# A change to a kernel

A Trainium2 kernel in Tile for eight cores. Each change is traced through the code before it is run; then its result is given, and at the end why.

## The inputs

From the reference program:

~~~python
D_MODEL = 2048
BATCH = 1
SEQ = 256
DEPTH = 1
MIX_WIDTH = D_MODEL
GROUP_WIDTH = MIX_WIDTH // 4
HEAD_DIM = 128
N_HEADS_PER_MIXER = GROUP_WIDTH // HEAD_DIM
CHUNK = 128
SHORT_CONV = 3
CONFORMER_CONV = 31
POOL_WINDOWS = (2, 4, 8, 16)
POOL_GROUP = GROUP_WIDTH // len(POOL_WINDOWS)
D_FF = ((8 * D_MODEL // 3 + 255) // 256) * 256
PLE_DIM = 256
EPS = 1e-6
A_COLS = 2 * GROUP_WIDTH
B_COLS = 3 * GROUP_WIDTH
C_COLS = 2 * GROUP_WIDTH
D_COLS = GROUP_WIDTH
IN_COLS = A_COLS + B_COLS + C_COLS + D_COLS
kernel_name = "hybrid_sgu_conv_conformer_pool_trunk"
_drawn_inputs = setup_float32
def setup_float32(seed: int = 0) -> dict:
    key = jax.random.key(0)
    ks = jax.random.split(key, 24)
    f = jnp.float32
    L, D, G, H, hd = DEPTH, D_MODEL, GROUP_WIDTH, N_HEADS_PER_MIXER, HEAD_DIM
    nrm = lambda k, shape, scale: jax.random.normal(k, shape, f) * scale
    gain = lambda k, shape: 1.0 + 0.05 * jax.random.normal(k, shape, f)
    return {
        "x": jax.random.normal(ks[0], (BATCH, SEQ, D), f),
        "p": jax.random.normal(ks[1], (DEPTH, BATCH, SEQ, PLE_DIM), f),
        "norm_mix_g": gain(ks[2], (L, D)),
        "w_in": nrm(ks[3], (L, D, IN_COLS), D ** -0.5),
        "sgu_ln_g": gain(ks[4], (L, H, hd)),
        "sgu_ln_b": nrm(ks[5], (L, H, hd), 0.02),
        "sgu_w": nrm(ks[6], (L, H, CHUNK, CHUNK), CHUNK ** -0.5),
        "sgu_b": gain(ks[7], (L, H, CHUNK)),
        "sc_conv_w": nrm(ks[8], (L, SHORT_CONV, G), SHORT_CONV ** -0.5),
        "cf_conv_w": nrm(ks[9], (L, CONFORMER_CONV, G), CONFORMER_CONV ** -0.5),
        "cf_conv_b": nrm(ks[10], (L, G), 0.02),
        "cf_ln_g": gain(ks[11], (L, G)),
        "cf_ln_b": nrm(ks[12], (L, G), 0.02),
        "pool_w": nrm(ks[13], (L, len(POOL_WINDOWS), POOL_GROUP, POOL_GROUP), POOL_GROUP ** -0.5),
        "pool_scale": 0.5 + 0.1 * jax.random.normal(ks[14], (L, G), f),
        "w_out": nrm(ks[15], (L, MIX_WIDTH, D), MIX_WIDTH ** -0.5),
        "norm_ffn_g": gain(ks[16], (L, D)),
        "w_gate": nrm(ks[17], (L, D, D_FF), D ** -0.5),
        "w_up": nrm(ks[18], (L, D, D_FF), D ** -0.5),
        "w_down": nrm(ks[19], (L, D_FF, D), D_FF ** -0.5),
        "norm_ple_g": gain(ks[20], (L, D)),
        "w_ple_gate": nrm(ks[21], (L, D, D), D ** -0.5),
        "w_ple_proj": nrm(ks[22], (L, PLE_DIM, D), PLE_DIM ** -0.5),
        "final_norm_g": gain(ks[23], (D,)),
    }
def setup_float32(seed=0):
    import zlib
    import numpy as np
    out = dict(_drawn_inputs(seed))
    spreads = {}
    factors = {'sgu_ln_g': 5.978,
     'sgu_ln_b': 28.433,
     'sgu_b': 4.227,
     'cf_conv_b': 5.047,
     'cf_ln_g': 3.636,
     'cf_ln_b': 8.0,
     'norm_ple_g': 34.316,
     'pool_scale': 3.359,
     'norm_ffn_g': 3.495}
    for name, (base, spread) in spreads.items():
        noise = np.random.default_rng([zlib.crc32(name.encode()), seed]).standard_normal(out[name].shape)
        drawn = base * np.exp(spread * noise) if base else spread * noise
        out[name] = __import__('jax').numpy.asarray(drawn.astype(out[name].dtype))
    for name, factor in factors.items():
        out[name] = (out[name] * factor).astype(out[name].dtype)
    return out
def setup_inputs():
    return {k: jnp.asarray(v).astype(jnp.bfloat16) for k, v in setup_float32(0).items()}
~~~

## The kernel

This version passes the check below.

~~~python
import concourse.bass as bass
from concourse import mybir
from concourse.masks import make_identity
ALL = ("core_a", "core_b", "hbm")
AB = ("core_a", "core_b")
BF = mybir.dt.bfloat16
F32 = mybir.dt.float32
ACT = mybir.ActivationFunctionType
ALU = mybir.AluOpType
ET = mybir.EngineType
EPS = 1e-6
D = 2048
SQD = float(D) ** 0.5
GROUPS = [list(range(8))]
def input_shard_spec():
    return {
        "w_in": (None, None, ALL),
        "w_out": (None, None, ALL),
        "w_gate": (None, None, ALL),
        "w_up": (None, None, ALL),
        "w_down": (None, ALL, None),
        "w_ple_gate": (None, None, ALL),
        "w_ple_proj": (None, None, ALL),
        "sgu_ln_g": (None, AB, None),
        "sgu_ln_b": (None, AB, None),
        "sgu_w": (None, AB, None, None),
        "sgu_b": (None, AB, None),
        "sc_conv_w": (None, None, AB),
        "cf_conv_w": (None, None, AB),
        "cf_conv_b": (None, AB),
        "cf_ln_g": (None, AB),
        "cf_ln_b": (None, AB),
        "pool_w": (None, AB, None, None),
        "pool_scale": (None, AB),
        "norm_ffn_g": (None, ALL),
        "norm_ple_g": (None, ALL),
        "final_norm_g": (ALL,),
    }
def kernel(tc, ins, outs):
    with tc.manual_schedule(engines={ET.PE, ET.Pool, ET.SP, ET.DVE, ET.Activation}):
        body(tc, ins, outs)
def body(tc, ins, outs):
    nc = tc.nc
    out = outs[0]
    SYNC = mybir.DependencyInfo(mybir.DependencyClass.Sync, mybir.DependencyReason.DATA)
    with tc.sbuf_pool(name="sb", bufs=1) as sb, tc.psum_pool(name="ps", bufs=1) as ps:
        def T(shape, dt, name, tag=None):
            return sb.tile(shape, dt, name=name, tag=tag or name)
        def big():
            return ps.tile([128, 512], F32, name="big", tag="big", bufs=4)
        def sm():
            return ps.tile([128, 512], F32, name="sm", tag="sm", bufs=4)
        zr = T([128, 8, 160], BF, "zr")
        cst = T([128, 8, 6], F32, "cst")
        obd = T([128, 8, 256], BF, "obd")
        oa = T([128, 8, 128], BF, "oa")
        o2 = T([128, 8, 128], BF, "o2")
        y10 = [T([128, 8, 128], BF, f"y10_{j}") for j in range(2)]
        y11 = T([128, 8, 256], BF, "y11")
        s1t = [T([128, 9, 1], F32, f"s1_{n}") for n in range(2)]
        pr0 = T([128, 8, 256], BF, "pr0")
        pr1 = [T([128, 8, 128], BF, f"pr1_{j}") for j in range(2)]
        y20 = T([128, 8, 256], BF, "y20")
        y21 = [T([128, 8, 128], BF, f"y21_{j}") for j in range(2)]
        s2t = [T([128, 9, 1], F32, f"s2_{n}") for n in range(2)]
        fo = [[T([128, 8, 128], BF, f"fo_{n}{j}") for j in range(2)] for n in range(2)]
        s3t = [T([128, 9, 2], F32, f"s3_{n}") for n in range(2)]
        s1, s2, s3 = ([t[:, 0:8] for t in ts] for ts in (s1t, s2t, s3t))
        shared = [zr, cst, obd, oa, o2, pr0, y20, y11] + y10 + s1 + pr1 + y21 + s2 + fo[0] + fo[1] + s3
        with tc.collective(replica_groups=GROUPS, shared_outs=[t[:] for t in shared], sems=24) as cc:
            sem_i = [0]
            def bcast(dst, src, **kw):
                s = cc.sems[sem_i[0]]
                sem_i[0] += 1
                inc = cc.remote_dma_broadcast_einops(dst[:], src, remote_sem=s, **kw)
                cc.wait_inc(s, inc, acquire=[dst[:]])
                return cc.last_trigger
            GATHER = "R p c -> S p R c"
            onesb = T([128, 128], BF, "onesb")
            nc.vector.memset(onesb[:], 1.0)
            ident = T([128, 128], BF, "ident")
            make_identity(nc, ident[:])
            wq = []
            def wload(dst, src, after=None, deep=None):
                i = nc.sync.dma_start(out=dst, in_=src)
                if deep and len(wq) >= deep:
                    tc.add_manual_dep(i.ins, wq[-deep].ins.name, SYNC, reason="pace")
                if after is not None:
                    tc.add_manual_dep(i.ins, after.ins.name, SYNC, reason="gate")
                wq.append(i)
            x = ins["x"][0]
            xs = T([128, 2, D], BF, "xs")
            gm = T([16, 128], BF, "gm")
            nc.scalar.dma_start(out=gm[:], in_=ins["norm_mix_g"][0].rearrange("(k p) -> k p", p=128))
            wload(xs[:, 0, :], x[0:128, :])
            w_in = T([128, 16, 512], BF, "w_in")
            win = ins["w_in"][0].rearrange("(k p) c -> p k c", p=128)
            for q in range(4):
                wload(w_in[:, 4 * q:4 * q + 4, :], win[:, 4 * q:4 * q + 4, :], deep=3)
                if q == 0:
                    wload(xs[:, 1, :], x[128:256, :])
            junk = T([128, D], BF, "junk")
            nc.scalar.activation(junk[:, 0:1], onesb[:, 0:1], ACT.Gelu_apprx_tanh)
            stk = T([34, 128], BF, "stk")
            stv = T([8, 128], BF, "stv")
            nc.scalar.dma_start(out=stk[0:31, :], in_=ins["cf_conv_w"][0])
            nc.scalar.dma_start(out=stk[31:34, :], in_=ins["sc_conv_w"][0])
            sguw = T([128, 128], BF, "sguw")
            nc.scalar.dma_start(out=sguw[:], in_=ins["sgu_w"][0, 0])
            poolw = T([128, 128], BF, "poolw")
            nc.scalar.dma_start(out=poolw[:], in_=ins["pool_w"][0, 0])
            def sload(dst, src):
                nc.gpsimd.dma_start(out=dst, in_=src)
            sload(stv[0:1, :], ins["sgu_ln_g"][0])
            sload(stv[1:2, :], ins["cf_ln_g"][:, :])
            sload(stv[2:3, :], ins["cf_ln_b"][:, :])
            sload(stv[3:4, :], ins["pool_scale"][:, :])
            sload(stv[4:6, :], ins["norm_ffn_g"][0].rearrange("(k p) -> k p", p=128))
            sload(stv[6:8, :], ins["norm_ple_g"][0].rearrange("(k p) -> k p", p=128))
            sgulb = T([1, 128], BF, "sgulb")
            sload(sgulb[:], ins["sgu_ln_b"][0])
            sgub = T([1, 128], BF, "sgub")
            sload(sgub[:], ins["sgu_b"][0])
            cfb = T([1, 128], BF, "cfb")
            sload(cfb[:], ins["cf_conv_b"][:, :])
            pid_sp = nc.sync.partition_id()
            xo = T([128, 2, 256], BF, "xo")
            wload(xo[:], x[:, bass.ds(pid_sp * 256, 256)].rearrange("(n p) c -> p n c", p=128))
            w_out = T([128, 16, 256], BF, "w_out")
            wo = ins["w_out"][0].rearrange("(k p) c -> p k c", p=128)
            pn = T([128, 2, 256], BF, "pn")
            wload(pn[:], ins["p"][0, 0].rearrange("(n p) c -> p n c", p=128))
            wproj = T([128, 2, 256], BF, "wproj")
            wload(wproj[:], ins["w_ple_proj"][0].rearrange("(k p) c -> p k c", p=128))
            for q in (3, 2, 1):
                wload(w_out[:, 4 * q:4 * q + 4, :], wo[:, 4 * q:4 * q + 4, :])
            wgu = {g: T([128, 16, 512], BF, f"wgu{g}") for g in range(3)}
            wg = ins["w_gate"][0].rearrange("(k p) c -> p k c", p=128)
            wu = ins["w_up"][0].rearrange("(k p) c -> p k c", p=128)
            ORDER = (2, 0, 1)
            later = [(w_out[:, 0:4, :], wo[:, 0:4, :])]
            for g in ORDER:
                cs = slice(448, 704) if g == 2 else slice(256 * g, 256 * g + 256)
                for w, off in ((wg, 0), (wu, 256)):
                    for q in range(4):
                        later.append((wgu[g][:, 4 * q:4 * q + 4, off:off + 256], w[:, 4 * q:4 * q + 4, cs]))
            wd = T([128, 6, D], BF, "wd")
            wdn = ins["w_down"][0]
            later.append((wd[0:64, 5, :], wdn[640:704, :]))
            for q in range(4):
                cs = slice(512 * q, 512 * q + 512)
                later.append((wd[:, 0:5, cs], wdn[0:640, cs].rearrange("(k p) c -> p k c", p=128)))
            late = T([128, 8192], BF, "late", "w_in")
            wple = late[:, 0:4096].rearrange("p (k c) -> p k c", k=16)
            parts_ = late[:, 4096:8192].rearrange("p (n s c) -> p n s c", n=2, s=8)
            wp = ins["w_ple_gate"][0].rearrange("(k p) c -> p k c", p=128)
            for q in range(2):
                later.append((wple[:, 8 * q:8 * q + 8, :], wp[:, 8 * q:8 * q + 8, :]))
            gfin = T([128, 256], BF, "gfin")
            later.append((gfin[:], ins["final_norm_g"][:].partition_broadcast(128)))
            def more(count, after=None, deep=None):
                for i in range(count):
                    if later:
                        wload(*later.pop(0), after=after if i == 0 else None, deep=deep)
            more(3)
            onesf = T([128, 128], F32, "onesf")
            nc.vector.memset(onesf[:], 1.0)
            for t in s1t + s2t + s3t:
                nc.vector.memset(t[:, 8:9, :], EPS * D / t.shape[2])
            mhalf = T([128, 2], F32, "mhalf")
            nc.vector.memset(mhalf[:], -0.5)
            tab = T([128, 8, 5], F32, "tab")
            nc.vector.memset(tab[:], 0.0)
            nc.vector.memset(tab[:, 1:8:2, 0:1], 1.0)
            nc.vector.memset(tab[:, 2:8, 1:2], 1.0)
            nc.vector.memset(tab[:, 4:8, 2:3], 1.0)
            nc.vector.memset(tab[:, 6:8, 3:4], 1.0)
            for h in range(4):
                nc.vector.memset(tab[:, 2 * h:2 * h + 2, 4:5], float(2 << h))
            def power(dst, src, n=1):
                nc.gpsimd.tensor_tensor(out=dst, in0=src, in1=mhalf[:, 0:n], op=ALU.pow)
            def rsqrt(dst, src, eps, n=1):
                nc.vector.tensor_scalar(dst, src, eps, None, op0=ALU.add)
                power(dst, dst, n)
            def rowcol(cols):
                for i, col in enumerate(cols):
                    nc.vector.tensor_scalar(dg[i][:], identf[:], col, SQD, op0=ALU.mult, op1=ALU.mult)
            def rowcast(dst, n=2):
                b = sm()
                for i in range(n):
                    nc.tensor.matmul(b[:, 128 * i:128 * i + 128], onesf[:], dg[i][:], start=True, stop=True)
                nc.vector.tensor_copy(dst, b[:, 0:128 * n])
            def warm(n):
                b = sm()
                for _ in range(n):
                    nc.tensor.matmul(b[:, 0:128], onesb[:], onesb[:], start=True, stop=True)
            warm(26)
            gp_ = sm()
            nc.tensor.matmul(gp_[:, 0:16], gm[:], ident[0:16, 0:16], start=True, stop=True)
            g_mix = T([128, 16], F32, "g_mix")
            nc.vector.tensor_copy(g_mix[:], gp_[:, 0:16])
            xT = T([128, 16, 256], BF, "xT")
            ssx = T([128, 2], F32, "ssx")
            rx = T([128, 2], F32, "rx")
            rxb = T([128, 256], F32, "rxb")
            dg = [T([128, 128], F32, f"dg{i}") for i in range(2)]
            identf = T([128, 128], F32, "identf")
            zp = [big() for _ in range(4)]
            def tpose(n, k4):
                tp = sm()
                for k in range(4):
                    kk = 4 * k4 + k
                    nc.tensor.matmul(tp[:, 128 * k:128 * k + 128], xs[:, n, 128 * kk:128 * kk + 128], ident[:], start=True, stop=True)
                ks = slice(4 * k4, 4 * k4 + 4)
                if k4 == 1:
                    for k in range(4):
                        kk = 4 * k4 + k
                        nc.scalar.activation(xT[:, kk, 128 * n:128 * n + 128], tp[:, 128 * k:128 * k + 128], ACT.Copy, scale=g_mix[:, kk:kk + 1])
                else:
                    nc.vector.tensor_tensor(out=xT[:, ks, 128 * n:128 * n + 128], in0=tp[:].rearrange("p (k t) -> p k t", k=4), in1=g_mix[:, ks].unsqueeze(2).to_broadcast([128, 4, 128]), op=ALU.mult)
            def zmm(k4, n0, n1):
                for c in range(4):
                    for k in range(4 * k4, 4 * k4 + 4):
                        nc.tensor.matmul(zp[c][:, 128 * n0:128 * n1], w_in[:, k, 128 * c:128 * c + 128], xT[:, k, 128 * n0:128 * n1], start=(k == 0 and n0 == 0), stop=(k == 15))
            zs = T([128, 8, 160], BF, "zs")
            diag = T([128, 34, 128], BF, "diag")
            vec = T([128, 8], F32, "vec")
            cvw = T([128, 34], F32, "cvw")
            wmT = T([128, 128], BF, "wmT")
            rw = T([1, 128], BF, "rw")
            bsgu = T([128, 128], F32, "bsgu")
            pos = T([128, 128], F32, "pos")
            nc.gpsimd.iota(pos[:], pattern=[[1, 128]], base=1, channel_multiplier=0, allow_small_or_imprecise_dtypes=True)
            nc.gpsimd.memset(zs[:, 0:8:2, 0:32], 0.0)
            nc.gpsimd.tensor_copy(identf[:], ident[:])
            def make_diag(eng, a, b):
                eng.tensor_tensor(out=diag[:, a:b, :], in0=ident[:].unsqueeze(1).to_broadcast([128, b - a, 128]), in1=cvw[:, a:b].unsqueeze(2).to_broadcast([128, b - a, 128]), op=ALU.mult)
            t0 = T([128, 1], F32, "t0")
            rcnt = T([128, 128], F32, "rcnt")
            for k4 in range(4):
                tpose(0, k4)
            nc.scalar.activation(junk[:], xs[:, 0, :], ACT.Square, accum_out=ssx[:, 0:1])
            warm(6)
            zmm(0, 0, 1)
            for k4 in range(4):
                tpose(1, k4)
            nc.scalar.activation(junk[:], xs[:, 1, :], ACT.Square, accum_out=ssx[:, 1:2])
            zmm(0, 1, 2)
            cv_ps = sm()
            nc.tensor.matmul(cv_ps[:, 0:34], stk[:], ident[0:34, 0:34], start=True, stop=True)
            nc.vector.tensor_scalar(cvw[:, 0:31], cv_ps[:, 0:31], 0.5, None, op0=ALU.mult)
            nc.vector.tensor_copy(cvw[:, 31:34], cv_ps[:, 31:34])
            make_diag(nc.gpsimd, 31, 34)
            make_diag(nc.vector, 0, 8)
            rsqrt(rx[:], ssx[:], EPS * D, 2)
            make_diag(nc.gpsimd, 14, 31)
            rowcol([rx[:, 0:1], rx[:, 1:2]])
            me = T([128, 5], F32, "me")
            pid_v = nc.vector.partition_id()
            nc.vector.tensor_copy(me[:], tab[:, bass.ds(pid_v, 1), :].rearrange("p a c -> p (a c)"))
            nc.vector.tensor_scalar(t0[:], me[:, 0:1], 128.0, None, op0=ALU.mult)
            nc.vector.tensor_scalar(rcnt[:], pos[:], t0[:, 0:1], me[:, 4:5], op0=ALU.add, op1=ALU.min)
            nc.vector.reciprocal(rcnt[:], rcnt[:])
            zmm(1, 0, 2)
            make_diag(nc.vector, 8, 14)
            rowcast(rxb[:])
            zmm(2, 0, 2)
            zmm(3, 0, 2)
            for c in range(4):
                nc.vector.tensor_tensor(out=zs[:, 2 * c + 1, 0:32], in0=zp[c][:, 96:128], in1=rxb[:, 96:128], op=ALU.mult)
                zi = nc.vector.tensor_tensor(out=zs[:, 2 * c:2 * c + 2, 32:160], in0=zp[c][:, 0:256].rearrange("p (n t) -> p n t", n=2), in1=rxb[:].rearrange("p (n t) -> p n t", n=2), op=ALU.mult)
            wt_ps = sm()
            nc.tensor.matmul(wt_ps[:, 0:128], sguw[:], ident[:], start=True, stop=True)
            nc.vector.tensor_copy(wmT[:], wt_ps[:, 0:128])
            bcast(zr, zs[:], rearrange="R p S t -> S p R t")
            more(5, after=zi)
            nc.gpsimd.affine_select(out=wmT[:], in_=wmT[:], pattern=[[1, 128]], compare_op=ALU.is_ge, fill=0.0, base=0, channel_multiplier=-1)
            vp = sm()
            nc.tensor.matmul(vp[:, 0:8], stv[:], ident[0:8, 0:8], start=True, stop=True)
            nc.scalar.activation(vec[:, 0:6], vp[:, 0:6], ACT.Copy)
            nc.scalar.activation(vec[:, 6:8], vp[:, 6:8], ACT.Copy, scale=0.5 * SQD)
            warm(6)
            rw_ps = sm()
            nc.tensor.matmul(rw_ps[0:1, 0:128], onesb[:, 0:1], wmT[:], start=True, stop=True)
            nc.scalar.activation(rw[:], rw_ps[0:1, 0:128], ACT.Copy)
            warm(6)
            bs_ps = sm()
            nc.tensor.matmul(bs_ps[:, 0:128], sgulb[:], rw[:], start=True, stop=False)
            nc.tensor.matmul(bs_ps[:, 0:128], onesb[0:1, :], sgub[:], start=False, stop=True)
            nc.scalar.activation(bsgu[:], bs_ps[:, 0:128], ACT.Copy)
            nc.gpsimd.memset(wd[64:128, 5, :], 0.0)
            latef = T([128, 8, 256], F32, "latef", "xT")
            h1 = [latef[:, n] for n in range(2)]
            pph = [latef[:, 2 + n] for n in range(2)]
            h2 = [latef[:, 4 + n] for n in range(2)]
            h3 = [latef[:, 6 + n] for n in range(2)]
            pT = T([128, 2, 256], BF, "pT")
            def p_transpose():
                for n in range(2):
                    tp = sm()
                    for k in range(2):
                        nc.tensor.matmul(tp[:, 128 * k:128 * k + 128], pn[:, n, 128 * k:128 * k + 128], ident[:], start=True, stop=True)
                    nc.scalar.activation(pT[:, :, 128 * n:128 * n + 128], tp[:, 0:256].rearrange("p (k t) -> p k t", k=2), ACT.Copy)
            def p_project():
                for n in range(2):
                    tp = sm()
                    for k in range(2):
                        nc.tensor.matmul(tp[:, 0:256], pT[:, k, 128 * n:128 * n + 128], wproj[:, k, :], start=(k == 0), stop=(k == 1))
                    nc.scalar.activation(pph[n], tp[:, 0:256], ACT.Copy, scale=0.5)
            p_transpose()
            warm(4)
            obds = T([128, 256], BF, "obds")
            oas = T([128, 128], BF, "oas")
            os2 = T([128, 128], BF, "os2")
            th = T([128, 160], F32, "th")
            nc.scalar.activation(th[:], zr[:, 6, :], ACT.Tanh, scale=0.5)
            guv = T([128, 2, 128], BF, "guv")
            nc.scalar.activation(guv[:, 1, :], zr[:, 1, 32:160], ACT.Gelu_apprx_tanh)
            nc.scalar.activation(guv[:, 0, :], zr[:, 0, 32:160], ACT.Gelu_apprx_tanh)
            hc = T([128, 160], BF, "hc")
            nc.vector.tensor_tensor(out=hc[:], in0=zr[:, 4, :], in1=zr[:, 2, :], op=ALU.mult)
            hh = T([128, 160], BF, "hh")
            nc.vector.scalar_tensor_tensor(out=hh[:], in0=th[:], scalar=1.0, in1=zr[:, 5, :], op0=ALU.add, op1=ALU.mult)
            nc.scalar.activation(junk[:, 0:1], onesb[:, 0:1], ACT.Silu)
            scp = sm()
            for j in range(3):
                nc.tensor.matmul(scp[:, 0:128], diag[:, 31 + j, :], hc[:, 30 + j:158 + j], start=(j == 0), stop=(j == 2))
            vt = sm()
            nc.tensor.matmul(vt[:, 0:128], guv[:, 1, :], ident[:], start=True, stop=True)
            cp = sm()
            def conv(a, b):
                for j in range(a, b):
                    nc.tensor.matmul(cp[:, 0:128], hh[:, 2 + j:130 + j], diag[:, j, :], start=(j == 0), stop=False)
            conv(0, 31)
            nc.tensor.matmul(cp[:, 0:128], onesb[0:1, :], cfb[:], start=False, stop=True)
            d = zr[:, 7, :]
            pa = T([128, 160], F32, "pa")
            pb = T([128, 160], F32, "pb")
            pc = T([128, 128], F32, "pc")
            pz = T([128, 128], BF, "pz")
            nc.gpsimd.tensor_tensor(out=pa[:, 1:160], in0=d[:, 1:160], in1=d[:, 0:159], op=ALU.add)
            vst6 = T([128, 6], F32, "vst6")
            vmv = T([128, 2], F32, "vmv")
            vr = T([128, 1], F32, "vr")
            nc.vector.scalar_tensor_tensor(out=pb[:, 3:160], in0=pa[:, 1:158], scalar=me[:, 1:2], in1=pa[:, 3:160], op0=ALU.mult, op1=ALU.add)
            nc.vector.bn_stats(out=vst6[:], in_=vt[:, 0:128])
            nc.vector.scalar_tensor_tensor(out=pa[:, 7:160], in0=pb[:, 3:156], scalar=me[:, 2:3], in1=pb[:, 7:160], op0=ALU.mult, op1=ALU.add)
            nc.vector.bn_aggr(out=vmv[:], in_=vst6[:])
            rsqrt(vr[:], vmv[:, 1:2], EPS)
            nc.vector.tensor_tensor(out=obds[:, 0:128], in0=scp[:, 0:128], in1=zr[:, 3, 32:160], op=ALU.mult)
            nc.vector.scalar_tensor_tensor(out=pb[:, 15:160], in0=pa[:, 7:152], scalar=me[:, 3:4], in1=pa[:, 15:160], op0=ALU.mult, op1=ALU.add)
            nc.vector.tensor_tensor(out=pc[:], in0=pb[:, 32:160], in1=rcnt[:], op=ALU.mult)
            nc.vector.tensor_tensor(out=pz[:], in0=pc[:], in1=d[:, 32:160], op=ALU.subtract)
            st6 = T([128, 6], F32, "st6")
            nc.vector.bn_stats(out=st6[:], in_=cp[:, 0:128])
            vh = T([128, 128], BF, "vh")
            nc.vector.tensor_scalar(vh[:], vt[:, 0:128], vmv[:, 0:1], vr[:, 0:1], op0=ALU.subtract, op1=ALU.mult)
            bcast(cst, st6[:], repeat=GATHER)
            pp = sm()
            nc.tensor.matmul(pp[:, 0:128], poolw[:], pz[:], start=True, stop=True)
            spp = sm()
            nc.tensor.matmul(spp[:, 0:128], vh[:], wmT[:], start=True, stop=True)
            nc.scalar.activation(obds[:, 128:256], pp[:, 0:128], ACT.Copy, scale=vec[:, 3:4])
            bcast(obd, obds[:], repeat=GATHER)
            sp2 = T([128, 128], F32, "sp2")
            nc.vector.scalar_tensor_tensor(out=sp2[:], in0=spp[:, 0:128], scalar=vec[:, 0:1], in1=bsgu[:], op0=ALU.mult, op1=ALU.add)
            nc.vector.tensor_tensor(out=oas[:], in0=sp2[:], in1=guv[:, 0, :], op=ALU.mult)
            bcast(oa, oas[:], repeat=GATHER)
            hps = [[big(), big()] for n in range(2)]
            def xadd(n):
                for j in range(2):
                    nc.tensor.matmul(hps[n][j][:, 0:128], xo[:, n, 128 * j:128 * j + 128], ident[:], start=True, stop=False)
            def omm(n, src, ks, base):
                for j in range(2):
                    for k in ks:
                        gi = base(k)
                        nc.tensor.matmul(hps[n][j][:, 0:128], w_out[:, k, 128 * j:128 * j + 128], src[:, 2 * (k % 4) + n, 128 * gi:128 * gi + 128], start=False, stop=(k == 11))
            BDK = (4, 5, 6, 7, 12, 13, 14, 15)
            for n in range(2):
                xadd(n)
            p_project()
            warm(22)
            cm = T([128, 2], F32, "cm")
            nc.vector.bn_aggr(out=cm[:], in_=cst[:].rearrange("p (h n) c -> p n h c", n=2)[:, bass.ds(pid_v % 2, 1)].rearrange("p n h c -> p (n h) c"))
            cr = T([128, 1], F32, "cr")
            rsqrt(cr[:], cm[:, 1:2], EPS)
            ch = T([128, 128], BF, "ch")
            nc.vector.tensor_scalar(ch[:], cp[:, 0:128], cm[:, 0:1], cr[:, 0:1], op0=ALU.subtract, op1=ALU.mult)
            chp = sm()
            nc.tensor.matmul(chp[:, 0:128], ch[:], ident[:], start=True, stop=True)
            gs = nc.scalar.activation(os2[:], chp[:, 0:128], ACT.Silu, scale=vec[:, 1:2], bias=vec[:, 2:3])
            bcast(o2, os2[:], repeat=GATHER)
            more(2, after=gs)
            def o_mm(n):
                omm(n, obd, BDK, lambda k: 0 if k < 8 else 1)
                omm(n, oa, range(4), lambda k: 0)
                omm(n, o2, range(8, 12), lambda k: 0)
            def sumsq(sq, name):
                sp_ = sm()
                for j in range(2):
                    nc.tensor.matmul(sp_[:, 0:1], sq[:, 128 * j:128 * j + 128], onesb[:, 0:1], start=(j == 0), stop=(j == 1))
                so = T([128, 1], F32, name)
                nc.vector.tensor_copy(so[:], sp_[:, 0:1])
                return so
            def total_r(parts, name):
                tot = T([128, 1], F32, name + "t")
                nc.vector.tensor_reduce(out=tot[:], in_=parts, axis=mybir.AxisListType.X, op=ALU.add)
                r = T([128, 1], F32, name + "r")
                power(r[:], tot[:])
                return r
            h1g = T([128, 2, 256], F32, "h1g")
            mid = T([128, 8, 256], BF, "mid", "xs")
            sqs = []
            for n in range(2):
                o_mm(n)
                y1s = mid[:, n]
                yi = nc.vector.tensor_scalar(y1s[:, 0:128], hps[n][0][:, 0:128], vec[:, 4:5], None, op0=ALU.mult)
                nc.scalar.activation(y1s[:, 128:256], hps[n][1][:, 0:128], ACT.Copy, scale=vec[:, 5:6])
                if n == 0:
                    for j in range(2):
                        bcast(y10[j], y1s[:, 128 * j:128 * j + 128], repeat=GATHER)
                    more(2, after=yi)
                else:
                    bcast(y11, y1s, repeat=GATHER)
                sq = mid[:, 2 + n]
                for j in range(2):
                    js = slice(128 * j, 128 * j + 128)
                    nc.scalar.activation(sq[:, js], hps[n][j][:, 0:128], ACT.Square)
                for j in range(2):
                    js = slice(128 * j, 128 * j + 128)
                    nc.vector.tensor_copy(h1[n][:, js], hps[n][j][:, 0:128])
                sqs.append(sq)
            for n in range(2):
                for j in range(2):
                    js = slice(128 * j, 128 * j + 128)
                    nc.vector.tensor_scalar(h1g[:, n, js], h1[n][:, js], vec[:, 6 + j:7 + j], None, op0=ALU.mult)
            def sums1():
                for n in range(2):
                    so = sumsq(sqs[n], f"as{n}")
                    t = bcast(s1[n], so[:], repeat=GATHER)
                more(100, after=t, deep=4)
            acts = [T([128, 6, 128], BF, f"act{n}") for n in range(2)]
            rb01 = T([128, 256], F32, "rb01")
            rbs = [rb01[:, 128 * n:128 * n + 128] for n in range(2)]
            for n in range(2):
                nc.gpsimd.memset(acts[n][64:128, 5, :], 0.0)
            nc.vector.tensor_copy(wgu[2][:, :, 256:320], wgu[2][:, :, 448:512])
            v2 = lambda ap: ap.rearrange("p (j t) -> p j t", j=2)
            pend = []
            def gate_up_mm(n, g):
                gp = big()
                w = wgu[g]
                if g < 2:
                    cols = [w[:, :, 128 * c:128 * c + 128] for c in range(4)]
                else:
                    cols = [w[:, :, c:c + 128] for c in (64, 192, 320)]
                cs_ = (0, 1, 2, 3) if g < 2 else (0, 2, 1)
                if n == 0 and g == ORDER[0]:
                    for j in range(2):
                        for c in cs_:
                            for r_ in range(8):
                                nc.tensor.matmul(gp[:, 128 * c:128 * c + 128], cols[c][:, 2 * r_ + j], y10[j][:, r_, :], start=(j == 0 and c == 0 and r_ == 0), stop=(j == 1 and r_ == 7 and c == cs_[-1]))
                        if j == 0:
                            sums1()
                    return gp
                for c in cs_:
                    if g == ORDER[0] and c == 2:
                        finish0()
                    for k in range(16):
                        src = y10[k % 2][:, k // 2, :] if n == 0 else y11[:, k // 2, 128 * (k % 2):128 * (k % 2) + 128]
                        nc.tensor.matmul(gp[:, 128 * c:128 * c + 128], cols[c][:, k], src, start=(k == 0), stop=(k == 15))
                return gp
            def gate_up_out(n, g, gp):
                act, rb = acts[n], rbs[n]
                rb2 = rb.unsqueeze(1).to_broadcast([128, 2, 128])
                t_ = sb.tile([128, 256], F32, name="fft", tag="fft", bufs=2)
                s_ = sb.tile([128, 256], F32, name="ffs", tag="ffs", bufs=2)
                u_ = sb.tile([128, 256], F32, name="ffu", tag="ffu", bufs=2)
                if g < 2:
                    nc.vector.tensor_tensor(out=v2(t_[:]), in0=v2(gp[:, 0:256]), in1=rb2, op=ALU.mult)
                    nc.scalar.activation(s_[:], t_[:], ACT.Silu)
                    nc.vector.tensor_tensor(out=v2(u_[:]), in0=v2(gp[:, 256:512]), in1=rb2, op=ALU.mult)
                    nc.vector.tensor_tensor(out=act[:, 2 * g:2 * g + 2, :], in0=v2(s_[:]), in1=v2(u_[:]), op=ALU.mult)
                else:
                    nc.scalar.activation(u_[0:64, 128:256], gp[64:128, 128:256], ACT.Copy)
                    nc.vector.tensor_tensor(out=t_[:, 0:128], in0=gp[:, 0:128], in1=rb, op=ALU.mult)
                    nc.vector.tensor_tensor(out=t_[0:64, 128:256], in0=gp[0:64, 128:256], in1=rb[0:64, :], op=ALU.mult)
                    nc.scalar.activation(s_[:, 0:128], t_[:, 0:128], ACT.Silu)
                    nc.scalar.activation(s_[0:64, 128:256], t_[0:64, 128:256], ACT.Silu)
                    nc.vector.tensor_tensor(out=u_[:, 0:128], in0=gp[:, 256:384], in1=rb, op=ALU.mult)
                    nc.vector.tensor_tensor(out=u_[0:64, 128:256], in0=u_[0:64, 128:256], in1=rb[0:64, :], op=ALU.mult)
                    nc.vector.tensor_tensor(out=act[:, 4, :], in0=s_[:, 0:128], in1=u_[:, 0:128], op=ALU.mult)
                    nc.vector.tensor_tensor(out=act[0:64, 5, :], in0=s_[0:64, 128:256], in1=u_[0:64, 128:256], op=ALU.mult)
            def finish0():
                tot = T([128, 2], F32, "ftot")
                for i in range(2):
                    nc.vector.tensor_reduce(out=tot[:, i:i + 1], in_=s1t[i][:, :, 0], axis=mybir.AxisListType.X, op=ALU.add)
                rf = T([128, 2], F32, "rf")
                power(rf[:], tot[:], 2)
                rowcol([rf[:, 0:1], rf[:, 1:2]])
                rowcast(rb01[:])
                gate_up_out(0, ORDER[0], pend[0])
            def gate_up(n, g):
                gp = gate_up_mm(n, g)
                if n == 0 and g == ORDER[0]:
                    pend.append(gp)
                else:
                    gate_up_out(n, g, gp)
            def down(n, cts, eng):
                dp = big()
                for c, ct in enumerate(cts):
                    for i, k in enumerate((4, 5, 0, 1, 2, 3)):
                        nc.tensor.matmul(dp[:, 128 * c:128 * c + 128], wd[:, k, 128 * ct:128 * ct + 128], acts[n][:, k, :], start=(i == 0), stop=(i == 5))
                return dp
            def evac(dst, src, i):
                if i % 2 == 0:
                    nc.vector.tensor_copy(dst, src)
                else:
                    nc.scalar.activation(dst, src, ACT.Copy)
            def down0():
                part = parts_[:, 0]
                for q in range(4):
                    dp = down(0, range(4 * q, 4 * q + 4), q)
                    evac(part[:, 2 * q:2 * q + 2, :].rearrange("p a b -> p (a b)"), dp[:], q)
                bcast(pr0, part, rearrange="R p S c -> S p R c")
            def down1(j, mid_=None):
                part = parts_[:, 1].rearrange("p s (j t) -> p j s t", j=2)[:, j]
                for q, (a, b) in enumerate(((0, 4), (4, 8)) if j == 0 else ((0, 4), (4, 6), (6, 8))):
                    dp = down(1, [2 * s + j for s in range(a, b)], q)
                    evac(part[:, a:b, :], dp[:, 0:128 * (b - a)].rearrange("p (s t) -> p s t", s=b - a), q + j)
                    if q == 0 and mid_:
                        mid_()
                bcast(pr1[j], part, rearrange="R p S c -> S p R c")
            plef = T([128, 8, 256], F32, "plef", "w_out")
            pts, phs = [[plef[:, 2 * i + n] for n in range(2)] for i in range(2)]
            hsum, gfs = plef[:, 4], plef[:, 5]
            y2s = [mid[:, 4 + n] for n in range(2)]
            sq2 = [mid[:, 6 + n] for n in range(2)]
            def fold(n, j):
                js = slice(128 * j, 128 * j + 128)
                if n == 0:
                    hs = hsum[:, js]
                    nc.vector.tensor_reduce(out=hs, in_=pr0[:, :, js].rearrange("p r c -> p c r"), axis=mybir.AxisListType.X, op=ALU.add)
                else:
                    hp = sm()
                    hs = hp[:, 0:128]
                    for r_ in range(8):
                        nc.tensor.matmul(hs, ident[:], pr1[j][:, r_, :], start=(r_ == 0), stop=(r_ == 7))
                nc.vector.scalar_tensor_tensor(out=y2s[n][:, js], in0=hs, scalar=vec[:, 6 + j:7 + j], in1=h1g[:, n, js], op0=ALU.mult, op1=ALU.add)
                if n == 1:
                    bcast(y21[j], y2s[1][:, js], repeat=GATHER)
                nc.vector.tensor_tensor(out=h2[n][:, js], in0=hs, in1=h1[n][:, js], op=ALU.add)
                nc.scalar.activation(sq2[n][:, js], h2[n][:, js], ACT.Square)
            h2p = [[T([128, 256], BF, f"h2p{n}{i}") for i in range(2)] for n in range(2)]
            def h2_split(n, j):
                js = slice(128 * j, 128 * j + 128)
                hi, lo = h2p[n]
                nc.scalar.activation(hi[:, js], h2[n][:, js], ACT.Copy)
                nc.vector.tensor_tensor(out=lo[:, js], in0=h2[n][:, js], in1=hi[:, js], op=ALU.subtract)
            def h2_t(n):
                h2t = sm()
                for j in range(2):
                    js = slice(128 * j, 128 * j + 128)
                    for i in range(2):
                        nc.tensor.matmul(h2t[:, js], h2p[n][i][:, js], ident[:], start=(i == 0), stop=(i == 1))
                return h2t
            def ple_mm(n, gp, j):
                for r_ in range(8):
                    k = 2 * r_ + j
                    lhs = y20[:, r_, 128 * j:128 * j + 128] if n == 0 else y21[j][:, r_, :]
                    nc.tensor.matmul(gp[:, 0:256], lhs, wple[:, k, :], start=(j == 0 and r_ == 0), stop=(j == 1 and r_ == 7))
            def ple_r(n):
                return total_r(s2t[n][:, :, 0], f"p{n}")
            def ple_out(n, gp, h2t, r, mid_=None):
                pt = pts[n]
                fs = T([128, 256], BF, f"fs{n}")
                fq = T([128, 2], F32, f"fq{n}")
                jj = [slice(0, 128), slice(128, 256)]
                for js in jj:
                    nc.scalar.activation(pt[:, js], gp[:, js], ACT.Tanh, scale=r[:, 0:1])
                for js in jj:
                    nc.vector.scalar_tensor_tensor(out=pt[:, js], in0=pt[:, js], scalar=1.0, in1=pph[n][:, js], op0=ALU.add, op1=ALU.mult)
                for j, js in enumerate(jj):
                    nc.vector.tensor_tensor(out=h3[n][:, js], in0=h2t[:, js], in1=pt[:, js], op=ALU.add)
                    nc.scalar.activation(junk[:, js], h3[n][:, js], ACT.Square, accum_out=fq[:, j:j + 1])
                    if j == 0 and mid_:
                        mid_()
                for j, js in enumerate(jj):
                    nc.vector.tensor_tensor(out=fs[:, js], in0=h3[n][:, js], in1=gfs[:, js], op=ALU.mult)
                bcast(fo[n][0], fs[:, 0:128], repeat=GATHER)
                bcast(s3[n], fq[:], repeat=GATHER)
                bcast(fo[n][1], fs[:, 128:256], repeat=GATHER)
            fins = T([128, 2, 8, 256], BF, "fins", "diag")
            def final_r(n):
                return total_r(s3t[n][:].rearrange("p r c -> p (r c)"), f"o{n}")
            def final(n, r):
                fin = fins[:, n]
                for q in range(2):
                    qs = slice(4 * q, 4 * q + 4)
                    for j in range(2):
                        o_ = fin[:, qs, 128 * j:128 * j + 128]
                        if q == 1 and j == 0:
                            nc.scalar.activation(o_, fo[n][j][:, qs, :], ACT.Copy, scale=r[:, 0:1])
                        else:
                            nc.vector.tensor_scalar(o_, fo[n][j][:, qs, :], r[:, 0:1], None, op0=ALU.mult)
                    nc.sync.dma_start(out=out[0, 128 * n:128 * n + 128, 1024 * q:1024 * q + 1024], in_=fin[:, qs, :].rearrange("p r c -> p (r c)"))
            for g in ORDER:
                for n in range(2):
                    gate_up(n, g)
            down0()
            down1(0)
            for j in range(2):
                fold(0, j)
            bcast(y20, y2s[0], repeat=GATHER)
            def half0():
                so = sumsq(sq2[0], "bs0")
                bcast(s2[0], so[:], repeat=GATHER)
                for j in range(2):
                    h2_split(0, j)
                nc.gpsimd.tensor_scalar(gfs, gfin[:], SQD, None, op0=ALU.mult)
            down1(1, half0)
            r0 = ple_r(0)
            fold(1, 0)
            h2t0 = h2_t(0)
            gp0 = sm()
            ple_mm(0, gp0, 0)
            fold(1, 1)
            ple_mm(0, gp0, 1)
            so = sumsq(sq2[1], "bs1")
            bcast(s2[1], so[:], repeat=GATHER)
            for j in range(2):
                h2_split(1, j)
            gp1 = sm()
            ple_mm(1, gp1, 0)
            h2t1 = h2_t(1)
            r1 = []
            ple_out(0, gp0, h2t0, r0, lambda: r1.append(ple_r(1)))
            ple_mm(1, gp1, 1)
            ple_out(1, gp1, h2t1, r1[0])
            final(0, final_r(0))
            final(1, final_r(1))
~~~

## The check

Each version is built for the chip and then run in the instruction-level simulator with its race detector on. The run must end, and the outputs must be finite and agree with the reference within bounds. A version can fail by a data race, a semaphore race, a deadlock, NaN or inf, wrong values, a read of memory that it has not written, or a refusal by the build. The simulator fills memory that was never written with NaN and refuses most reads of bytes that still belong to an earlier tile. Tile gives a tile its slot at its first write; tiles of one tag take their slots in the order in which the code first writes them, while other ready work may be reordered; a deadlock over slots is found when the kernel is built. The race detector takes semaphore waits and drains, with what follows from them, as order. Queue order serves between TensorE's matmuls and transposes, except in the row-tile case below; on another engine it does not order a compute instruction's write after an earlier compute instruction's read, whatever the distance. It also counts as data races, when nothing orders them, two engines on one PSUM bank and 32-partition quadrant, reads included; two matmuls from different row tiles of one tiling mode into one bank and quadrant; and two Pool instructions in which different Q7 cores both read or both write the same 16 partitions, the cores being counted from each operand's start partition. A wait on an engine's compute instruction covers its earlier compute instructions. Most reads of SBUF or PSUM bytes last written under another tensor's name are refused, padding included.

## Change 1, to the kernel above

~~~diff
--- before.py
+++ after.py
@@ -263,31 +263,22 @@
             nc.vector.reciprocal(rcnt[:], rcnt[:])
             zmm(1, 0, 2)
             make_diag(nc.vector, 8, 14)
+            zmm(2, 0, 2)
             rowcast(rxb[:])
-            zmm(2, 0, 2)
             zmm(3, 0, 2)
             for c in range(4):
                 nc.vector.tensor_tensor(out=zs[:, 2 * c + 1, 0:32], in0=zp[c][:, 96:128], in1=rxb[:, 96:128], op=ALU.mult)
                 zi = nc.vector.tensor_tensor(out=zs[:, 2 * c:2 * c + 2, 32:160], in0=zp[c][:, 0:256].rearrange("p (n t) -> p n t", n=2), in1=rxb[:].rearrange("p (n t) -> p n t", n=2), op=ALU.mult)
             wt_ps = sm()
             nc.tensor.matmul(wt_ps[:, 0:128], sguw[:], ident[:], start=True, stop=True)
-            nc.vector.tensor_copy(wmT[:], wt_ps[:, 0:128])
-            bcast(zr, zs[:], rearrange="R p S t -> S p R t")
-            more(5, after=zi)
+            nc.scalar.activation(wmT[:], wt_ps[:, 0:128], ACT.Copy)
             nc.gpsimd.affine_select(out=wmT[:], in_=wmT[:], pattern=[[1, 128]], compare_op=ALU.is_ge, fill=0.0, base=0, channel_multiplier=-1)
             vp = sm()
             nc.tensor.matmul(vp[:, 0:8], stv[:], ident[0:8, 0:8], start=True, stop=True)
             nc.scalar.activation(vec[:, 0:6], vp[:, 0:6], ACT.Copy)
             nc.scalar.activation(vec[:, 6:8], vp[:, 6:8], ACT.Copy, scale=0.5 * SQD)
-            warm(6)
-            rw_ps = sm()
-            nc.tensor.matmul(rw_ps[0:1, 0:128], onesb[:, 0:1], wmT[:], start=True, stop=True)
-            nc.scalar.activation(rw[:], rw_ps[0:1, 0:128], ACT.Copy)
-            warm(6)
-            bs_ps = sm()
-            nc.tensor.matmul(bs_ps[:, 0:128], sgulb[:], rw[:], start=True, stop=False)
-            nc.tensor.matmul(bs_ps[:, 0:128], onesb[0:1, :], sgub[:], start=False, stop=True)
-            nc.scalar.activation(bsgu[:], bs_ps[:, 0:128], ACT.Copy)
+            bcast(zr, zs[:], rearrange="R p S t -> S p R t")
+            more(5, after=zi)
             nc.gpsimd.memset(wd[64:128, 5, :], 0.0)
             latef = T([128, 8, 256], F32, "latef", "xT")
             h1 = [latef[:, n] for n in range(2)]
@@ -308,7 +299,15 @@
                         nc.tensor.matmul(tp[:, 0:256], pT[:, k, 128 * n:128 * n + 128], wproj[:, k, :], start=(k == 0), stop=(k == 1))
                     nc.scalar.activation(pph[n], tp[:, 0:256], ACT.Copy, scale=0.5)
             p_transpose()
-            warm(4)
+            rw_ps = sm()
+            nc.tensor.matmul(rw_ps[0:1, 0:128], onesb[:, 0:1], wmT[:], start=True, stop=True)
+            nc.scalar.activation(rw[:], rw_ps[0:1, 0:128], ACT.Copy)
+            warm(12)
+            bs_ps = sm()
+            nc.tensor.matmul(bs_ps[:, 0:128], sgulb[:], rw[:], start=True, stop=False)
+            nc.tensor.matmul(bs_ps[:, 0:128], onesb[0:1, :], sgub[:], start=False, stop=True)
+            nc.scalar.activation(bsgu[:], bs_ps[:, 0:128], ACT.Copy)
+            warm(10)
             obds = T([128, 256], BF, "obds")
             oas = T([128, 128], BF, "oas")
             os2 = T([128, 128], BF, "os2")
@@ -366,6 +365,7 @@
             nc.vector.scalar_tensor_tensor(out=sp2[:], in0=spp[:, 0:128], scalar=vec[:, 0:1], in1=bsgu[:], op0=ALU.mult, op1=ALU.add)
             nc.vector.tensor_tensor(out=oas[:], in0=sp2[:], in1=guv[:, 0, :], op=ALU.mult)
             bcast(oa, oas[:], repeat=GATHER)
+            nc.vector.tensor_copy(wgu[2][:, :, 256:320], wgu[2][:, :, 448:512])
             hps = [[big(), big()] for n in range(2)]
             def xadd(n):
                 for j in range(2):
@@ -444,7 +444,6 @@
             rbs = [rb01[:, 128 * n:128 * n + 128] for n in range(2)]
             for n in range(2):
                 nc.gpsimd.memset(acts[n][64:128, 5, :], 0.0)
-            nc.vector.tensor_copy(wgu[2][:, :, 256:320], wgu[2][:, :, 448:512])
             v2 = lambda ap: ap.rearrange("p (j t) -> p j t", j=2)
             pend = []
             def gate_up_mm(n, g):
@@ -604,10 +603,12 @@
                         else:
                             nc.vector.tensor_scalar(o_, fo[n][j][:, qs, :], r[:, 0:1], None, op0=ALU.mult)
                     nc.sync.dma_start(out=out[0, 128 * n:128 * n + 128, 1024 * q:1024 * q + 1024], in_=fin[:, qs, :].rearrange("p r c -> p (r c)"))
-            for g in ORDER:
+            for g in ORDER[:2]:
                 for n in range(2):
                     gate_up(n, g)
+            gate_up(0, ORDER[2])
             down0()
+            gate_up(1, ORDER[2])
             down1(0)
             for j in range(2):
                 fold(0, j)
~~~

### Trace

1. Hunks in order.
 - `zmm(2, 0, 2)` goes ahead of `rowcast(rxb[:])`. It touches PSUM tags big (`zp`) and sm, plus `rxb`.
 - The `wmT` evacuation changes from DVE to ScalarE. `bcast(zr, ...)` and `more(5, after=zi)` move behind the `vp` work.
 - The `rw_ps`/`bs_ps` chain moves behind `p_transpose()`, and the warm counts change.
 - `tensor_copy(wgu[2][:, :, 256:320], wgu[2][:, :, 448:512])` moves from after the h1 loop to just after `bcast(oa, ...)`.
 - The tail runs `down0()` between `gate_up(0, ORDER[2])` and `gate_up(1, ORDER[2])`.

2. `zmm(2)` before `rowcast`. Does anything need `rxb` sooner? Its first readers are the `zs` multiplies, still behind both. `zmm(2)` reads `xT` k = 8..11, written by `tpose(n, 2)` for both n. The `start` flag is true only at k == 0 with n0 == 0, so no flag changes. `rowcast` takes an sm tile while the zmms use `zp`, which are big tiles, so no bank is shared. Closed.

3. `nc.scalar.activation(wmT[:], wt_ps[:, 0:128], ACT.Copy)`. The Trainium skill lets ScalarE read PSUM and write bf16 to SBUF. The Pool `affine_select` on `wmT` follows, and the tile dependency gives it a wait. Closed.

4. `bcast(zr)` moved. Are the semaphore numbers permuted? `sem_i` goes up once per call, and the next call is still `bcast(cst)`, so zr keeps semaphore 0. `zs` is fully written before it, and the first `zr` reader is the Tanh, still later. Closed.

5. The `rw`/`bsgu` chain. `rw_ps` reads `wmT` after the select; `bs_ps` reads `rw`, `sgulb` and `sgub`, all loaded. `bsgu` is first read in the `sp2` line, later still. Could four sm slots cycle? The new order is wt, vp, tp, tp, rw, warm, bs, warm, scp, vt, cp. Each tile through the second warm is finished by its own matmuls or a ScalarE copy that does not depend on a later sm tile. Closed.

6. The moved wgu copy. Which loads into `wgu[2]` precede it in the code? With `ORDER = (2, 0, 1)`, `later` holds:
 - index 0: `w_out[:, 0:4]`;
 - indices 1–4: the gate half of `wgu[2]`, q = 0..3, columns 0:256;
 - indices 5–8: the up half, q = 0..3, columns 256:512;
 - index 9: the first load of `wgu[0]`.

 `more(3)` pops 0, 1, 2. `more(5, after=zi)` pops 3, 4, 5, 6, 7. Index 8, `wgu[2][:, 12:16, 256:512]`, goes only with `more(2, after=gs)`, which pops 8 and 9.

7. Where is `more(2, after=gs)` relative to the copy? It follows `bcast(o2, ...)`, after `chp` and the Silu, whereas the copy now stands before `hps` is created. The old place was after both `more(2, after=gs)` and `more(2, after=yi)`, so index 8 was then traced first. Now it is traced after the copy.

8. Does another write fill `wgu[2][:, 12:16, 448:512]`? Gate loads stop at column 256, and up q = 0, 1, 2 cover k = 0..11 only. No memset touches `wgu`, and its tag `wgu2` is its own. So the copy reads 4 × 64 = 256 bf16 elements per partition that nothing has written. Dependency tracking cannot order a read behind a write traced later; it instead makes the DMA a write after this read. The DMA is also gated on `gs`, and the copy does not wait for it.

9. What follows if the read went through? Index 8 then overwrites columns 256:320 for k = 12..15 with up columns 448:512, where 640:704 belong. The column group `w[:, :, 192:320]` would be wrong for those k, giving finite wrong values. This is second to the read itself. No cycle arises, since the copy waits only for indices 5–7 and for the write-side conflicts.

10. The tail. `down0()` reads `acts[0]`, k = 0..5: slots 4, 5 from g = 2, then 0, 1 from g = 0, then 2, 3 from `gate_up(0, 1)`, which precedes it. Row half 64:128 of slot 5 has its memset. `parts_` shares `late` with `wple` but in columns 4096:8192. `gate_up(1, 1)` writes `acts[1]` before `down1(0)`. `finish0` belongs to n = 1 with g = 2, unchanged. Broadcast order stays pr0, pr1. Closed.

11. Weighing: the places in steps 2–5 and 10 close. Steps 6–8 leave a read that no schedule can save, since the missing load is traced behind the reader and is held for `gs`. The wrong weights of step 9 come later than the read. The forecast is a failure by reading never-written bytes of `wgu[2]`, with wrong values as the weaker alternative.

Verdict before the run: it reads memory that it has not written, or goes out of bounds (chance of passing: 3 in 100).

### Result

The version read memory that it had not written, or went out of bounds.

~~~text
concourse.bass_interp.WorkerFailure: Worker process crashed during simulation: 1 (exit code 1), 2 (exit code 1), 3 (exit code 1), 4 (exit code 1), 5 (exit code 1), 6 (exit code 1), 7 (exit code 1), 8 (exit code 1)
Worker 1 raised RuntimeError: Attempt to read data for sbuf tensor wgu2_182 (id: 49) accessed memory that's partially uninitialized
(The other workers' errors are in this exception's `raised`, and on stderr.)
~~~

## Trying a fix

Steps 6–8 found it: `wgu2_182` in the message is `wgu[2]`, whose index 8 load follows the moved copy. `more(5, after=zi)` stops at index 7. Popping six traces that load first and keeps the copy early; moving the copy back would undo that line.

~~~diff
--- before.py
+++ after.py
@@ -279,5 +279,5 @@
             nc.scalar.activation(vec[:, 6:8], vp[:, 6:8], ACT.Copy, scale=0.5 * SQD)
             bcast(zr, zs[:], rearrange="R p S t -> S p R t")
-            more(5, after=zi)
+            more(6, after=zi)
             nc.gpsimd.memset(wd[64:128, 5, :], 0.0)
             latef = T([128, 8, 256], F32, "latef", "xT")
~~~

Three plus six pops trace indices 0 to 8, so all of `wgu[2]` is written in the code before the copy, which waits for the up-half loads, indices 5 to 8. The first of the six waits for `zi`, which does not depend on the copy, so no cycle arises. Later calls pop one entry further, still into `wgu[0]`, and `more(100)` takes the rest; space is unchanged. The remaining risk is a second fault hidden in the reordered chain or tail, where the trace found none. Chance of passing: 88 in 100.

The patched version passed the check.

The pass confirms that with index 8 traced ahead of the copy the kernel runs and agrees with the reference; it was not run on a chip. The patch cures the fault and keeps every move of the change. It gives up the hold of index 8 behind `gs`, and the later `more` calls shift by one entry. Placing the copy just behind `more(2, after=gs)` would also supply the load, but gives up part of the move; that was not run.

## Why change 1 failed

The deciding rule is the check's refusal to read unwritten memory: most reads need a writer traced before them, and no dependency that Tile draws makes them wait for a write traced later. Before the change, the copy stood behind `more(2, after=gs)`, which issued the missing load. On a chip the result would be wrong too, by the overwrite that step 9 describes, after a copy of stale bytes (not run).

The trace in hindsight. Steps 6 to 8 decided it, and they hold. The result settles that the read itself is refused, ahead of the wrong weights that step 9 named as second. The pass of the patched version shows that the places closed in steps 2 to 5 and 10 hold together under the check; none was tested alone. The wrong weights are absent there, because index 8 is loaded before the copy.

To carry over. When a read is moved ahead in a kernel that issues loads from a queue by count, recount which entries have been popped by that point, and check that every piece of the source was loaded in the code before the new place.
